# A change to a kernel

A Trainium2 kernel in raw Bass. Each change is traced through the code before it is run; then its result is given, and at the end why.

## The inputs

From the reference program:

~~~python
D_MODEL = 1024
BATCH = 1
SEQ = 256
DEPTH = 2
HEAD_DIM = 64
A_HEADS = 8
A_KV = 2
B_HEADS = 8
B_KV = 2
C_HEADS = 16
D_FF = 2816
GRID_W = 64
Q_BLOCK = 128
WINDOW = 128
NA_KH = 8
NA_KW = 16
ROPE_THETA = 10000.0
EPS = 1e-6
EVEN_IN = (A_HEADS + 2 * A_KV + B_HEADS + 2 * B_KV) * HEAD_DIM
EVEN_OUT = (A_HEADS + B_HEADS) * HEAD_DIM
ODD_IN = 3 * C_HEADS * HEAD_DIM
ODD_OUT = C_HEADS * HEAD_DIM
NEG_INF = -1e30
DEPTH_2 = 1
N_META = 16
BLK = 128
META_BLK = BLK
MLA_HEADS = 6
MLA_Q_RANK = 256
MLA_KV_RANK = 128
MLA_NOPE = 64
MLA_ROPE = 32
MLA_V = 64
DIFF_HEADS = 4
DIFF_QK = 32
DIFF_V = 2 * DIFF_QK
SWA_HEADS = 6
SWA_KV_HEADS = 2
SWA_HD = 64
REL_BUCKETS = 32
REL_MAX_DIST = 128
N_BIAS_HEADS = DIFF_HEADS + SWA_HEADS
D_FF_2 = -(-(8 * D_MODEL) // (3 * 256)) * 256
NEG_INF_2 = -1e30
D_IN = sum(IN_WIDTHS)
IN_OFFSETS = tuple(sum(IN_WIDTHS[:i + 1]) for i in range(len(IN_WIDTHS) - 1))
D_MIX = MLA_HEADS * MLA_V + DIFF_HEADS * DIFF_V + SWA_HEADS * SWA_HD
def setup_inputs(seed=0):
    out = dict(first_inputs(seed))
    for name, value in second_inputs(seed + 1).items():
        if name != "x":
            out[name + "_2"] = value
    return out
def setup_inputs(seed=0):
    import zlib
    import numpy as np
    out = dict(_drawn_inputs(seed))
    spreads = {}
    factors = {'a_q_norm': 5.744,
     'a_k_norm': 6.304,
     'b_sink': 8.0,
     'c_rel_bias': 2.761,
     'attn_norm_2': 3.943,
     'mla_q_norm_2': 8.0,
     'mla_kv_norm_2': 8.0,
     'diff_lambda_2': 64.0,
     'diff_subln_2': 39.177,
     'swa_sinks_2': 43.236,
     'ffn_norm_2': 4.041,
     'final_norm_2': 8.119}
    for name, (base, spread) in spreads.items():
        noise = np.random.default_rng([zlib.crc32(name.encode()), seed]).standard_normal(out[name].shape)
        drawn = base * np.exp(spread * noise) if base else spread * noise
        out[name] = __import__('jax').numpy.asarray(drawn.astype(out[name].dtype))
    for name, factor in factors.items():
        out[name] = (out[name] * factor).astype(out[name].dtype)
    return out
~~~

## The kernel

This version passes the check below. Parts that the changes do not touch are left out, as marked.

~~~python
import math
from contextlib import ExitStack
import numpy as np
import concourse.bass as bass
from concourse import mybir
F32 = mybir.dt.float32
F32R = mybir.dt.float32r
ACT = mybir.ActivationFunctionType
ALU = mybir.AluOpType
AX = mybir.AxisListType
P = 128
D = 1024
SEQ = 256
TT = SEQ // P
KT = D // P
FF = 2816
FT = FF // P
RING = 6
# ... lines 19 to 21 left out
HD = 64
GRID_W = 64
ROWS = SEQ // GRID_W
KH, KW = 8, 16
META = 16
KEYS2 = SEQ + META
KEY_AT = (0, P + META)
META_AT = P
SEEN = (P + META, KEYS2)
NEG = -1e30
THETA = 10000.0
WINDOW = 128
N_BIAS = 10
REACH = KEYS2 - 1
NB_DIST = REACH + SEQ + 1
# ... lines 37 to 43 left out
META_COLS = [(256, 160, 0), (256, 256, 160), (0, 256, 416), (128, 256, 672)]
E_TMP1, E_TMP2, E_KDUP, E_SQ = 1536, 2048, 2560, 3072
S_CQ, S_CKV, S_KR, S_DQ, S_DK, S_DV, S_SQ, S_SK, S_SV = 0, 256, 384, 416, 672, 928, 1184, 1568, 1696
S_Q, S_K, S_V, S_KDUP, S_DO = 1824, 2400, 2976, 3360, 3616
WORK = 3872
M_CKV, M_KR, M_DK, M_DV, M_SK, M_SV, M_K, M_V, M_KDUP = 0, 128, 160, 416, 672, 800, 928, 1504, 1888
MWORK = 2144
MLA_H, NOPE, ROT, QK = 6, 64, 32, 96
DIFF_H, DQK = 4, 32
SWA_H = 6
LAM_INIT = 0.8 - 0.6 * math.exp(-0.3 * 0)
def rope_table(pos, dim):
    inv = np.float32(THETA) ** (-np.arange(0, dim, 2, dtype=np.float32) / np.float32(dim))
    ang = pos.astype(np.float32)[:, None] * inv[None, :]
    c, s = np.cos(ang), np.sin(ang)
    return np.concatenate([c, c], 1), np.concatenate([-s, s], 1)
def t5_bucket(n):
    exact = 16
    nf = np.maximum(n, exact).astype(np.float32)
    large = exact + (np.log(nf / exact) / math.log(128 / exact) * (32 - exact)).astype(np.int32)
    return np.where(n < exact, np.maximum(n, 0), np.minimum(large, 31))
def constant_parts():
    pos = np.arange(SEQ)
    tiles = lambda a: a.reshape(TT, P, -1).transpose(1, 0, 2).reshape(P, -1)
    c1, s1 = rope_table(pos, HD)
    cr, sr = rope_table(pos // GRID_W, HD // 2)
    cc, sc = rope_table(pos % GRID_W, HD // 2)
    c2, s2 = rope_table(pos + META, ROT)
    cm, sm = rope_table(np.arange(META), ROT)
    pad = lambda a: np.concatenate([a, np.zeros((P - META, a.shape[1]), a.dtype)])
    q, k = pos[:, None], pos[None, :]
    band = np.where(np.abs(q - k) <= WINDOW, 0.0, NEG)
    start = np.clip(pos % GRID_W - KW // 2, 0, GRID_W - KW)[:, None]
    near = np.where((k % GRID_W >= start) & (k % GRID_W < start + KW), 0.0, NEG)
# ... lines 78 to 94 stand in the diff
    CONST_AT[_name] = (sum(w for _, w in CONST_AT.values()), _a.shape[1])
N_CONST = sum(w for _, w in CONST_AT.values())
STEPS = [("ffn", 3 * FT), ("even", 12), ("out", KT), ("ffn", 3 * FT), ("ffn", 3 * FT), ("odd", 24),
         ("out", KT), ("ffn", 3 * FT), ("second", 16), ("out", KT), ("ffn", 3 * FT)]
FIRST = [sum(n for _, n in STEPS[:i]) for i in range(len(STEPS))]
BLOCKS = sum(n for _, n in STEPS)
class Unit:
    def __init__(self, u, q, k, base, rows, bias=None, mask=None, sink=None, t=None, v=None,
                 out=None, diff=None):
        self.u, self.q, self.k, self.base, self.rows = u, q, k, base, rows
        self.bias, self.mask, self.sink, self.t, self.v, self.out, self.diff = bias, mask, sink, t, v, out, diff
def make_units():
    u = t = b = 0
    even, odd, second = [], [], []
    for m in range(2):
        for h in range(8):
            even.append(Unit(u, 4 * m + h // 2, 2 * m + h // 4, 64 * (h % 2), HD,
                             mask="band" if m else None, sink=h if m else None, t=t,
                             v=("e", m, h // 4), out=(4 * m + h // 2, h % 2)))
            u, t = u + 1, t + 1
    for h in range(16):
        odd.append(Unit(u, h // 2, h // 2, 64 * (h % 2), HD, bias=b, t=t, v=("o", h),
                        out=(h // 2, h % 2)))
        u, t, b = u + 1, t + 1, b + 1
    for kind, first, n in [("mla", 0, 2), ("diff", 0, 2), ("mla", 2, 2), ("diff", 2, 2), ("swa", 0, 6), ("mla", 4, 2)]:
# ... lines 120 to 136 left out
EVEN_U, ODD_U, SECOND_U = make_units()
LAST_OF_BIAS = {x.bias: x.u for x in ODD_U + SECOND_U if x.bias is not None}
N_BT = 4
N_PB = 3
ALL_UNITS = EVEN_U + ODD_U + SECOND_U
DIFF_BEFORE = [SECOND_U[16].u, SECOND_U[18].u]
# ... lines 143 to 165 left out
    for kind, n in STEPS:
# ... lines 167 to 169 left out
def build(nc, a, out):
    ctx = ExitStack()
    with ctx:
        def sb(name, shape, dt=F32):
            return ctx.enter_context(nc.sbuf_tensor("sb_" + name, shape, dt))
        def sem(name):
            return ctx.enter_context(nc.semaphore(name))
        w_raw = sb("w_raw", [P, RING, BLK])
        w_hi = sb("w_hi", [P, RING, BLK], F32R)
        w_lo = sb("w_lo", [P, RING, BLK], F32R)
# ... lines 180 to 186 left out
        qt = sb("qt", [P, 11, SEQ])
        kt = sb("kt", [P, 10, KEYS2])
        prob = sb("prob", [P, N_PB, TT, KEYS2])
        prob_t = sb("prob_t", [P, 2, 3 * SEQ])
        bias_t = sb("bias_t", [P, N_BT, TT, KEYS2])
# ... lines 192 to 196 left out
        row6 = sb("row6", [P, SEQ])[:, :]
        axial = sb("axial", [P, 4, TT, HD])
        head_gain = sb("head_gain", [P, 2 * HD + 256 + 128 + HD])
        gain_last = qt[:, 0:4, :].rearrange("p a c -> p (a c)")
# ... lines 201 to 208 stand in the diff
        y = ctx.enter_context(nc.psum_tensor("y", [P, 4, 512], F32))
        def const_of(name):
            at, w = CONST_AT[name]
            return const[:, at:at + w]
        def table(name):
            return const_of(name).rearrange("p (t c) -> p t c", t=TT)
        ident = const_of("ident")
# ... lines 216 to 218 left out
        tanhs = flat[:, 2048:2560].rearrange("p (b c) -> p b c", b=2)
        gated = flat[:, 2560:3072].rearrange("p (b c) -> p b c", b=2)
        hidden = flat[:, 3072:3584].rearrange("p (b c) -> p b c", b=2)
        xn = flat[:, 3584:3584 + TT * D].rearrange("p (t c) -> p t c", t=TT)
# ... lines 223 to 228 stand in the diff
        gain_meta = kt[0:META, 6:10, :].rearrange("p a c -> p (a c)")[:, 0:D]
        def out_pair(kind, pair):
            if kind == "odd" and pair < 3:
                return hid_t[:, pair, :, :].rearrange("p s c -> p (s c)")
            if kind == "odd" and pair < 5:
                return out_t[:, pair - 3, :]
            return act_t[:, pair, :]
        def out_of(un):
            return out_pair("odd" if is_odd(un) else None, un.out[0])
        def x_bank(b):
            return x[:, 2 * b:2 * b + 2, :].rearrange("p k c -> p (k c)")
        meta_x, meta_xn = mwork[:, 0:D], mwork[:, D:2 * D]
# ... lines 241 to 252 left out
        loaded = [sem(f"loaded{i}") for i in range(RING)]
        gain_rows_loaded, gain_turned, gain_ready = sem("gain_rows_loaded"), sem("gain_turned"), sem("gain_ready")
        gains_loaded, ones_set = sem("gains_loaded"), sem("ones_set")
        bias_loaded = [sem(f"bias_loaded{i}") for i in range(N_BT)]
        x_loaded, consts_loaded, stored, dist_stored = sem("x_loaded"), sem("consts_loaded"), sem("stored"), sem("dist_stored")
        hi_done, lo_done, block_used = sem("hi_done"), sem("lo_done"), sem("block_used")
        squares, pool_step, rstd_ready, xn_ready = sem("squares"), sem("pool_step"), sem("rstd_ready"), sem("xn_ready")
        x_turned, h_hi, h_split, x_updated = sem("x_turned"), sem("h_hi"), sem("h_split"), sem("x_updated")
        inner_squares, inner_added = sem("inner_squares"), sem("inner_added")
        sums_added, sums_made, mean_ready = sem("sums_added"), sem("sums_made"), sem("mean_ready")
        diag6_ready, row6_made, row6_copied, x_scaled = sem("diag6_ready"), sem("row6_made"), sem("row6_copied"), sem("x_scaled")
        meta_squares, meta_rstd, meta_xn_ready, meta_turned = sem("meta_squares"), sem("meta_rstd"), sem("meta_xn_ready"), sem("meta_turned")
        meta_hi, meta_split, out_squares, out_rstd = sem("meta_hi"), sem("meta_split"), sem("out_squares"), sem("out_rstd")
        half_copied, gu_summed, tanh_done, gated_ready = sem("half_copied"), sem("gu_summed"), sem("tanh_done"), sem("gated_ready")
        hidden_ready, hidden_hi, hidden_split = sem("hidden_ready"), sem("hidden_hi"), sem("hidden_split")
        y_first, dve_step, y_bank = sem("y_first"), sem("dve_step"), sem("y_bank")
        proj_ready, head_sums, head_rstd, prep_done = sem("proj_ready"), sem("head_sums"), sem("head_rstd"), sem("prep_done")
        meta_ready, job_done, job_copied = sem("meta_ready"), sem("job_done"), sem("job_copied")
        scores_ready, max_ready, exp_ready = sem("scores_ready"), sem("max_ready"), sem("exp_ready")
        probs_ready, probs_turned, probs_t_ready = sem("probs_ready"), sem("probs_turned"), sem("probs_t_ready")
# ... lines 273 to 279 stand in the diff
        diff_copied, latent_made = sem("diff_copied"), sem("latent_made")
        latent_copied, pool_kdup, latent_loaded = sem("latent_copied"), sem("pool_kdup"), sem("latent_loaded")
        NORMS = [0, 1, 2, 3, 4, 5, 7, 8]
        INDEX = {j: i for i, j in enumerate(NORMS)}
        GAIN_AT = {0: 0, 3: 1, 1: 2, 4: 3, 2: 4, 5: 5, 6: 6, 7: 8, 8: 7}
        GAIN_COL = {j: KT * (9 if j == 7 else at) for j, at in GAIN_AT.items()}
        FINAL, INNER, META_NORM = 9, 6, 10
        RSTD_COL = {j: 2 * i for j, i in INDEX.items()} | {FINAL: 16, INNER: 18, META_NORM: 20}
        latent_qt, latent_kt = prob_t[:, 0, 0:2 * SEQ], prob_t[:, 1, 0:KEYS2]
# ... lines 289 to 294 left out
        PLAN = [("norm", 0), ("ffn", 0, 0), ("norm", 1), ("mix", 1, "even"), ("norm", 2), ("ffn", 3, 1),
                ("norm", 3), ("ffn", 4, 2), ("norm", 4), ("mix", 5, "odd"), ("norm", 5), ("ffn", 7, 3),
                ("norm", 7), ("mix", 8, "second"), ("norm", 8), ("ffn", 10, 4)]
        MIX = {
            "even": (a["even_w_in"][0], EVEN_GROUPS, a["even_w_out"][0], EVEN_U, 0),
            "odd": (a["odd_w_qkv"][0], ODD_GROUPS, a["odd_w_out"][0], ODD_U, 3),
            "second": (a["w_in_2"][0], IN2_GROUPS, a["w_out_2"][0], SECOND_U, 5),
        }
        LATENT_STEPS = [(2, 2), (2, 3), (3, 0), (3, 1), (3, 2), (3, 3)]
        BIASES = {"odd": (0, 16), "second": (16, N_BIAS)}
# ... lines 305 to 309 left out
        def jobs_of(kind):
            jobs = []
            if kind == "even":
                for m, (q0, k0) in enumerate([(0, 0), (768, 256)]):
                    for c in (0, 2):
                        jobs.append(([(wcol(t, q0 + P * (c + i)), i * SEQ + t * P) for i in range(2) for t in range(TT)],
                                     P, 2 * SEQ, qt[:, 4 * m + c:4 * m + c + 2, :], HD ** -0.5))
                    jobs.append(([(wcol(t, E_KDUP + k0 + P * i), i * SEQ + t * P) for i in range(2) for t in range(TT)],
                                 P, 2 * SEQ, kt[:, 2 * m:2 * m + 2, 0:SEQ], 1.0))
            if kind in ("diff", "swa", "mla"):
# ... lines 320 to 323 left out
                for c in range(0, nq, 2):
                    n = min(2, nq - c)
                    jobs.append(([(wcol(t, q0 + w * (c + i), w), i * SEQ + t * P) for i in range(n) for t in range(TT)],
                                 w, n * SEQ, qt[0:w, cq + c:cq + c + n, :], scale))
                for c in range(nk):
                    src = [(wcol(t, k0 + w * c, w), KEY_AT[t]) for t in range(TT)]
                    src.append((mwork[0:META, m0 + w * c:m0 + w * c + w], META_AT))
                    jobs.append((src, w, KEYS2, kt[0:w, ck + c, :], 1.0))
            return jobs
        JOBS = {}
        n_jobs = 0
        for kind in ("even", "mla", "diff", "swa"):
# ... lines 336 to 341 stand in the diff
            def load(n, slot, src, width):
                if not isinstance(n, int) or n >= RING:
                    sp.wait_ge(lo_done, n - RING + 1)
                dst = w_raw[:, slot, 0:width[0] * width[1]].rearrange("p (k c) -> p k c", k=width[0])
                sp.dma_start(dst, src).then_inc(loaded[slot], 16)
            def ffn_loads(n0, gate, up, down):
# ... lines 348 to 350 left out
                def columns(n, slot, f):
                    load(n, slot % RING, gate_v[:, :, bass.ds(f * P, P)], (KT, P))
                    load(n + 1, (slot + 1) % RING, up_v[:, :, bass.ds(f * P, P)], (KT, P))
                def rows(n, slot, f):
                    src = down[bass.ds(f * P, P), :].rearrange("p (k c) -> p k c", k=1)
                    load(n, slot % RING, src, (1, D))
# ... lines 357 to 364 left out
                with sp.Fori(first, FT // 2 - 2) as i:
# ... lines 366 to 371 left out
                columns(n - 10, n - 10, FT - 3)
                rows(n - 8, n - 8, FT - 4)
                columns(n - 7, n - 7, FT - 2)
# ... lines 375 to 391 stand in the diff
                if step[0] == "ffn":
                    ffn_loads(FIRST[step[1]], *FFN_W[step[2]])
                if step[0] == "mix":
                    w_in, groups, w_out, _, _ = MIX[step[2]]
                    n = FIRST[step[1]]
                    w_in_v = w_in.rearrange("(k p) c -> p k c", p=P)
                    for c0, w in groups:
                        for k in range(0, KT, 2):
# ... lines 400 to 431 stand in the diff
            sp.wait_ge(stored, 16 * TT)
        @block.gpsimd
        def _(pool):
# ... lines 435 to 439 left out
            def sum_inner_squares():
                acc = sq_acc[:, 1, :]
                pool.wait_ge(inner_squares, 2)
                chain(nc.gpsimd.tensor_tensor(acc, inner_sq[:, 0, :], inner_sq[:, 1, :], ALU.add))
                pool.wait_ge(inner_squares, 3)
                chain(nc.gpsimd.tensor_tensor(acc, acc, inner_sq[:, 2, :], ALU.add))
                pool.wait_ge(inner_squares, 4)
                nc.gpsimd.tensor_tensor(acc, acc, inner_sq[:, 3, :], ALU.add).then_inc(inner_added, 1)
            def power(dst, src, rows=P):
                return nc.gpsimd.tensor_tensor(dst, src, minus_half[0:rows, :].broadcast_to([rows, src.shape[1]]), ALU.pow)
            def norm_rstd(j):
# ... lines 451 to 454 left out
                if j == 7:
# ... lines 456 to 460 left out
                    chain(nc.gpsimd.tensor_scalar(m7, m7, 1.0, EPS, ALU.mult, ALU.add))
# ... lines 462 to 469 left out
            def rows_rstd(done, count, rows, c, sem_out):
                pool.wait_ge(done, count)
                chain(nc.gpsimd.tensor_scalar(mean_sq[0:rows, c:c + 1], sq_sum[0:rows, c:c + 1], 1.0 / D, EPS, ALU.mult, ALU.add))
                power(rstd[0:rows, c:c + 1], mean_sq[0:rows, c:c + 1], rows).then_inc(sem_out, 1)
            def head_norm(count, c0, c1, width, rows=P):
                pool.wait_ge(head_sums, count)
                chain(nc.gpsimd.tensor_scalar(hmean[0:rows, c0:c1], hsum[0:rows, c0:c1], 1.0 / width, EPS, ALU.mult, ALU.add))
                nc.gpsimd.tensor_tensor(hrstd[0:rows, c0:c1], hmean[0:rows, c0:c1],
                                        minus_half[0:rows, :].broadcast_to([rows, c1 - c0]), ALU.pow).then_inc(head_rstd, 1)
# ... lines 479 to 491 stand in the diff
                                 (ckv_gain, a["mla_kv_norm_2"][0]), (sub_gain, a["diff_subln_2"][0]),
# ... lines 493 to 503 stand in the diff
                    swapped = g.rearrange("p (a c) -> p a c", a=2)
                    dst = axial[:, 2 * i + 1].rearrange("p t (a c) -> p t a c", a=2)
                    for t in range(TT):
                        for c0, c1 in ((0, 16), (16, 0)):
# ... lines 508 to 523 stand in the diff
            for step in PLAN:
                if step[0] == "norm":
                    norm_rstd(step[1])
# ... lines 527 to 532 stand in the diff
                    pool.dma_start(w_qb, a["mla_w_qb_2"][0].rearrange("(k p) c -> p k c", p=P)).then_inc(latent_loaded, 16)
                    pool.dma_start(w_kvb, a["mla_w_kvb_2"][0]).then_inc(latent_loaded, 16)
                if step[0] == "mix" and step[2] == "even":
                    head_norm(1, 0, 16, HD)
# ... lines 537 to 548 stand in the diff
                            dst = work[:, t, S_KDUP:S_KDUP + 256].rearrange("p (v d c) -> p v d c", v=2, d=2)[:, :, d, :]
                            nc.gpsimd.tensor_copy(dst, work[:, t, S_SK:S_SK + P].rearrange("p (v c) -> p v c", v=2))
                    pool.wait_ge(meta_ready, 4)
                    for d in range(2):
# ... lines 553 to 559 stand in the diff
                rows_rstd(out_squares, t + 1, P, RSTD_COL[FINAL] + t, out_rstd)
        @block.scalar
        def _(act):
            def split_hi(n, slot, loads, w=BLK, first=False):
                act.wait_ge(loaded[slot], 16 * loads)
                if not first:
                    act.wait_ge(block_used, n - RING + 1)
                nc.scalar.activation(w_hi[:, slot, 0:w], w_raw[:, slot, 0:w], ACT.Copy).then_inc(hi_done, 1)
            def split_any(n):
                if n < BLOCKS:
                    split_hi(n, n % RING, n // RING + 1, WIDTH_OF[n], n < RING)
            def norm(j):
# ... lines 572 to 589 left out
                if j == 7:
                    g6 = GAIN_COL[INNER]
                    for b in range(4):
                        for c, k in enumerate((2 * b, 2 * b + 1)):
# ... lines 594 to 600 stand in the diff
                act.wait_ge(meta_turned, 1)
                nc.scalar.activation(meta_v[:, :, 0, :], y[:, 2, 0:KT * META].rearrange("p (k c) -> p k c", k=KT), ACT.Copy).then_inc(meta_hi, 1)
            def final_norm():
                for t in range(TT):
# ... lines 605 to 669 left out
            def copy_jobs(kind, first=0, end=None):
                j0, _ = JOBS[kind]
                for j, (_, rows, w, dst, scale) in list(enumerate(jobs_of(kind)))[first:end]:
                    act.wait_ge(job_done, j0 + j + 1)
                    src = y[0:rows, (j0 + j) % 4, 0:w]
                    if len(dst.shape) == 3:
                        src = src.rearrange("p (a c) -> p a c", a=dst.shape[1])
                    nc.scalar.activation(dst, src, ACT.Copy, scale=scale).then_inc(job_copied, 1)
            def exp(un):
                act.wait_ge(max_ready, un.u + 1)
                b = un.u % N_PB
                plain = un.bias is None and not un.mask
                for t in range(TT):
                    w = width_of(un, t)
                    src = gu[:, un.u % 2, t, 0:w] if plain else prob[:, b, t, 0:w]
                    ins = nc.scalar.activation(prob[:, b, t, 0:w], src, ACT.Exp,
                                               bias=neg_max[:, b, t:t + 1], accum_out=p_sum[:, b, t:t + 1])
# ... lines 687 to 698 left out
            def finish_unit(un):
                if un.diff:
                    act.wait_ge(pv_done, un.t + 1)
                    h = un.diff[0]
                    dst = work[:, :, S_DO + HD * h:S_DO + HD * h + HD]
                    nc.scalar.activation(dst, y[:, 2 + out_bank(un), 0:P].rearrange("p (t c) -> p t c", t=TT), ACT.Copy).then_inc(diff_copied, 1)
# ... lines 705 to 707 left out
            def attention(units):
                for i, un in enumerate(units):
# ... lines 710 to 715 left out
                    if units is SECOND_U and i in (16, 18):
                        pair = (i - 16) // 2
                        act.wait_ge(job_done, n_jobs + pair + 1)
                        nc.scalar.activation(act_t[:, 3 + pair, 0:SEQ], y[:, diff_bank(pair), 0:SEQ], ACT.Copy).then_inc(diff_hi, 1)
# ... lines 720 to 737 left out
            def latent_copy(step):
# ... lines 739 to 745 left out
                else:
# ... lines 747 to 749 left out
                    for w in range(2):
                        src = y[0:rows, 3 * w, 0:384].rearrange("p (h c) -> p h c", h=3)
# ... lines 752 to 756 left out
            def mix(kind, n0):
# ... lines 758 to 761 left out
                for j, (c0, w) in enumerate(groups):
# ... lines 763 to 783 left out
                    if kind == "second":
                        m0, mw, dst = META_COLS[j]
                        nc.scalar.activation(mwork[0:META, dst:dst + mw], y[0:META, 1 + j % 2, 0:mw], ACT.Copy).then_inc(meta_ready, 1)
                if kind == "even":
                    act.wait_ge(lam_sums, 1)
                    nc.scalar.activation(lam_e, lam_s, ACT.Exp).then_inc(lam_exp, 1)
# ... lines 790 to 817 left out
            for at, name in ((1, "mix_norm"), (2, "ffn2_norm")):
                act.dma_start(gain_rows[2 * KT * at:2 * KT * (at + 1), :], a[name].rearrange("l (k p) -> (l k) p", p=P)).then_inc(gains_loaded, 16)
            for at, src in ((6, a["final_norm"]), (7, a["ffn_norm_2"][0]), (8, a["attn_norm_2"][0])):
                act.dma_start(gain_rows[KT * at:KT * (at + 1), :], src.rearrange("(k p) -> k p", p=P)).then_inc(gains_loaded, 16)
# ... lines 822 to 838 left out
        def _(dve):
# ... lines 840 to 860 left out
            def to_x(version, b, scale):
                if version == 0:
                    dve.wait_ge(x_turned, b + 1)
# ... lines 864 to 895 left out
            def add_squares(j):
# ... lines 897 to 902 left out
                nc.vector.tensor_tensor(acc, acc, x_sq[:, 3, :], ALU.add).then_inc(sums_added, 1)
# ... lines 904 to 937 left out
            def add_half(tile, b, w):
                dve.wait_ge(half_copied, tile * 2 + (w + 1))
                nc.vector.tensor_tensor(sums[:, b, w, :], gu[:, b, w, 0:SEQ], halves[:, b, w, :], ALU.add).then_inc(gu_summed, 1)
# ... lines 941 to 943 left out
            def gate(tile, b):
                dve.wait_ge(tanh_done, tile + 1)
                nc.vector.scalar_tensor_tensor(out=gated[:, b, :], in0=tanhs[:, b, :], scalar=1.0, in1=sums[:, b, 0, :],
                                               op0=ALU.add, op1=ALU.mult).then_inc(gated_ready, 1)
# ... lines 948 to 997 left out
            def rope(v, cos, sin, half, outs, tmp1, tmp2):
                rows, tiles, heads, w = v.shape
# ... lines 1000 to 1012 left out
            def head_sums_of(c0, n, s0):
                sums_v = hsum[:, s0:s0 + TT * n].rearrange("p (t h) -> p t h", t=TT)
                nc.vector.tensor_reduce(sums_v, heads_of(c0, n), AX.X, ALU.add).then_inc(head_sums, 1)
# ... lines 1016 to 1077 left out
            def latent_norm(src, count, s0, gain_v, rows, tiles, w):
# ... lines 1079 to 1083 left out
                nc.vector.tensor_reduce(hsum[0:rows, s0:s0 + tiles], prob[0:rows, 0, 0:tiles, 0:w], AX.X, ALU.add).then_inc(head_sums, 1)
# ... lines 1085 to 1109 left out
            def latent_rope():
# ... lines 1111 to 1114 left out
                chain(rope(v, table("cos2"), table("sin2"), 16, [v], tmp1, tmp2))
                one = work[:, :, S_KR:S_KR + ROT].rearrange("p t (h c) -> p t h c", h=1)
                chain(rope(one, table("cos2"), table("sin2"), 16, [one], tmp1[:, :, 0:1], tmp2[:, :, 0:1]))
                m_one = mwork[0:META, M_KR:M_KR + ROT].rearrange("p (t h c) -> p t h c", t=1, h=1)
                cm, sm = const_of("cosm")[0:META, None, :], const_of("sinm")[0:META, None, :]
                chain(rope(m_one, cm, sm, 16, [m_one], tmp1[0:META, 0:1, 0:1], tmp2[0:META, 0:1, 0:1]))
                for i in range(TT):
                    dst = work[:, i, S_K:S_K + MLA_H * QK].rearrange("p (h c) -> p h c", c=QK)[:, :, NOPE:]
                    nc.vector.tensor_copy(dst, one[:, i].broadcast_to([P, MLA_H, ROT]))
                dst = mwork[0:META, M_K:M_K + MLA_H * QK].rearrange("p (h c) -> p h c", c=QK)[:, :, NOPE:]
                nc.vector.tensor_copy(dst, m_one[:, 0].broadcast_to([META, MLA_H, ROT])).then_inc(prep_done, 1)
            def scores(un):
# ... lines 1127 to 1131 left out
                if un.u >= N_PB and ALL_UNITS[un.u - N_PB].diff and not ALL_UNITS[un.u - N_PB].diff[1]:
                    dve.wait_ge(probs_ready, ALL_UNITS[un.u - N_PB + 1].t + 1)
                src = gu[:, un.u % 2, 0, :].rearrange("p (t c) -> p t c", t=TT) if is_odd(un) else gu[:, un.u % 2, :, :]
                if un.bias is None and not un.mask:
# ... lines 1136 to 1142 stand in the diff
                for t in range(TT):
                    w = width_of(un, t)
                    ins = nc.vector.tensor_tensor_reduce(out=prob[:, b, t, 0:w], in0=src[:, t, 0:w], in1=added[:, t, 0:w], scale=1.0, scalar=-3e38,
                                                         op0=ALU.add, op1=ALU.max, accum_out=neg_max[:, b, t:t + 1])
# ... lines 1147 to 1151 left out
                ins.then_inc(max_ready, 1)
            def normalise(un):
                b = un.u % N_PB
                dve.wait_ge(exp_ready, un.u + 1)
                if un.sink is not None:
                    chain(nc.vector.tensor_tensor(p_sum[:, b, :], p_sum[:, b, :], e_sink[:, b, :], ALU.add))
                chain(nc.vector.reciprocal(p_rcp[:, b, :], p_sum[:, b, :]))
                if un.diff and un.diff[1]:
                    chain(nc.vector.tensor_scalar(p_rcp[:, b, :], p_rcp[:, b, :], lam, None, ALU.mult))
                    for t in range(TT):
                        w = width_of(un, t)
                        ins = nc.vector.scalar_tensor_tensor(out=prob[:, b, t, 0:w], in0=prob[:, b, t, 0:w], scalar=p_rcp[:, b, t:t + 1],
                                                             in1=prob[:, (b - 1) % N_PB, t, 0:w], op0=ALU.mult, op1=ALU.add)
# ... lines 1165 to 1172 left out
            def pair_lo(un):
                dve.wait_ge(out_hi, PAIR_NO[un.u] + 1)
                dst = out_of(un)
# ... lines 1176 to 1194 left out
            def to_heads(c, n0):
                dve.wait_ge(block_used, n0 + 9 + c)
                dst = (qt if c % 2 == 0 else kt)[:, c // 2, 0:SEQ]
# ... lines 1198 to 1218 left out
            diff_out = work[:, :, S_DO:S_DO + DIFF_H * HD].rearrange("p t (h c) -> p t h c", c=HD)
            def diff_sums():
                dve.wait_ge(diff_copied, DIFF_H)
                tmp = heads_of(S_CQ, DIFF_H)
# ... lines 1223 to 1225 left out
                nc.vector.tensor_reduce(hsum[:, 8:16].rearrange("p (t h) -> p t h", t=TT), tmp, AX.X, ALU.add).then_inc(head_sums, 1)
            def diff_scale():
                dve.wait_ge(head_rstd, 6)
                rs = hrstd[:, 8:16].rearrange("p (t h) -> p t h", t=TT)
                for i in range(TT):
                    ins = nc.vector.tensor_tensor(diff_out[:, i], diff_out[:, i], rs[:, i, :, None].broadcast_to([P, DIFF_H, HD]), ALU.mult)
                chain(ins)
                for i in range(TT):
                    ins = nc.vector.scalar_tensor_tensor(out=diff_out[:, i], in0=diff_out[:, i], scalar=1.0 - LAM_INIT,
                                                         in1=sub_gain[:, None, :].broadcast_to([P, DIFF_H, HD]), op0=ALU.mult, op1=ALU.mult)
                ins.then_inc(prep_done, 1)
            def diff_lo(i):
                dve.wait_ge(diff_hi, i + 1)
# ... lines 1239 to 1252 stand in the diff
                chain(nc.vector.tensor_scalar(lam, lam, -LAM_INIT, None, ALU.add))
            def mix(kind, n0):
                _, groups, _, units, _ = MIX[kind]
                n = n0 + AHEAD + 4 * len(groups)
# ... lines 1257 to 1259 left out
                if kind == "odd":
# ... lines 1261 to 1265 left out
                if kind == "second":
                    second_groups(n0)
                if kind != "odd":
                    attention(units)
                for k in range(KT - 2):
                    split_any(n)
                    n += 1
                    if kind == "second" and k == 1:
# ... lines 1274 to 1304 left out
        def _(pe):
            def first_transposes():
# ... lines 1307 to 1310 left out
                for b in range(4):
# ... lines 1312 to 1315 left out
                    ins.then_inc(x_turned, 1)
# ... lines 1317 to 1552 left out
            def unit_scores(un):
                b = un.u % 2
                if un.u >= 2:
                    pe.wait_ge(max_ready, un.u - 1)
# ... lines 1557 to 1565 left out
            def odd_chunk(c, n0):
# ... lines 1567 to 1569 left out
                if c < 2:
                    pe.wait_ge(proj_ready, MIX["odd"][4] + c + 1)
# ... lines 1572 to 1580 left out
            def odd_scores(pair):
                pe.wait_ge(qk_ready, 2 * pair + 2)
                units = ODD_U[2 * pair:2 * pair + 2]
                for un in units:
                    pe.wait_ge(max_ready, un.u - 1)
# ... lines 1586 to 1592 left out
            def odd_turn(un):
                pe.wait_ge(probs_ready, un.t + 1)
                pe.wait_ge(probs_t_ready, un.t - 1 if un.u - ODD_U[0].u >= 2 else ODD_U[0].t)
                for c in range(2):
                    for t in range(TT):
                        at = c * SEQ + t * P
# ... lines 1599 to 1626 left out
            def turn_probs(un):
# ... lines 1628 to 1631 left out
                if un.u < SECOND_U[0].u:
                    for c in range(2):
                        for t in range(TT):
                            at = c * SEQ + t * P
# ... lines 1636 to 1642 left out
            def values_of(un, c):
                kind, *z = un.v
                c0, m0 = {"e": (640 + 768 * z[0], 0), "o": (0, 0), "d": (S_DV, M_DV), "s": (S_SV, M_SV),
                          "m": (S_V, M_V)}[kind]
                c0, m0 = c0 + HD * z[-1], m0 + HD * z[-1]
                return work[:, c, c0:c0 + HD] if c < 2 else mwork[0:META, m0:m0 + HD]
            def values(un):
                pe.wait_ge(probs_t_ready, un.t + 1)
                bank = 2 + out_bank(un)
# ... lines 1652 to 1673 left out
            for un in ALL_UNITS:
                if un.u in DIFF_BEFORE:
                    pair = DIFF_BEFORE.index(un.u)
                    diff_bank_wait[pair] = last_user[BANK_NO["diff", pair] % 2]
# ... lines 1678 to 1680 left out
                bank = out_bank(un)
                waits = []
                if un.diff or un.out[1] == 0:
                    if bank in last_user:
                        waits.append(last_user[bank])
# ... lines 1686 to 1690 left out
            def attention(units, jobs):
                turned = None
                for i, un in enumerate(units):
# ... lines 1694 to 1705 left out
                    if units is SECOND_U and i in (16, 18):
                        pair = (i - 16) // 2
                        pe.wait_ge(prep_done, 5)
                        pe.wait_ge(*diff_bank_wait[pair])
                        for t in range(TT):
                            ins = nc.tensor.transpose(y[:, diff_bank(pair), t * P:(t + 1) * P], wcol(t, S_DO + pair * P), ident)
# ... lines 1712 to 1718 stand in the diff
                ins.then_inc(dist_done, 1)
            def meta_transposes():
                pe.wait_ge(meta_xn_ready, 1)
                for k in range(KT):
                    ins = nc.tensor.transpose(y[:, 2, k * META:(k + 1) * META], meta_xn[0:META, k * P:(k + 1) * P], ident[0:META, 0:META])
                ins.then_inc(meta_turned, 1)
            def mix(kind, n0, j):
                _, groups, _, units, _ = MIX[kind]
                project(kind, n0, j)
                if kind != "odd":
# ... lines 1729 to 1733 left out
                if kind == "even":
                    pe.wait_ge(dist_ready, 1)
# ... lines 1736 to 1780 left out
def kernel(**inputs):
# ... lines 1782 to 1785 left out
    const, onehot = constants()
# ... lines 1787 to 1794 left out
~~~

## The check

Each version is built for the chip and then run in the instruction-level simulator with its race detector on. The run must end, and the outputs must be finite and agree with the reference within bounds. A version can fail by a data race, a semaphore race, a deadlock, NaN or inf, wrong values, a read of memory that it has not written, or a refusal by the build. The simulator fills memory that was never written with NaN and refuses most reads of bytes that still belong to an earlier tile.

## Change 1, to the kernel above

~~~diff
--- before.py
+++ after.py
@@ -78,17 +78,19 @@
     meta = np.zeros((SEQ, META))
     keys2 = lambda a: np.concatenate([a[:, :P], meta, a[:, P:]], 1)
     causal = keys2(np.where(k <= q, 0.0, NEG))
-    window = keys2(np.where((k <= q) & (q - k < WINDOW), 0.0, NEG))
     return {
         "ident": np.eye(P), "cos1": tiles(c1), "sin1": tiles(s1),
         "cosa": tiles(np.concatenate([cr, cc], 1)), "sina": tiles(np.concatenate([sr, sc], 1)),
         "cos2": tiles(c2), "sin2": tiles(s2), "cosm": pad(cm), "sinm": pad(sm),
-        "band": tiles(band), "near": near[:P], "causal": tiles(causal), "window": tiles(window),
+        "band": tiles(band), "near": near[:P, :GRID_W], "causal": tiles(causal),
     }
 def constants():
     parts = constant_parts()
-    onehot = np.zeros((32, NB_DIST))
-    onehot[t5_bucket(REACH - np.arange(NB_DIST)), np.arange(NB_DIST)] = 1.0
+    dist = REACH - np.arange(NB_DIST)
+    onehot = np.zeros((32, 2 * NB_DIST))
+    onehot[t5_bucket(dist), np.arange(NB_DIST)] = 1.0
+    onehot[:DIFF_H, NB_DIST:] = np.where(dist >= 0, 0.0, NEG)
+    onehot[DIFF_H:N_BIAS, NB_DIST:] = np.where((dist >= 0) & (dist < WINDOW), 0.0, NEG)
     return (np.concatenate(list(parts.values()), 1).astype(np.float32), onehot.astype(np.float32))
 CONST_AT = {}
 for _name, _a in constant_parts().items():
@@ -201,8 +203,9 @@
         w_qb = qt[:, 5:10, :].rearrange("p a c -> p (a c)")[:, 0:2 * MLA_H * QK].rearrange("p (k c) -> p k c", k=2)
         w_kvb = kt[:, 4:7, :].rearrange("p a c -> p (a c)")[:, 0:MLA_H * 128]
         onehot = qt[0:32, 0:3, :].rearrange("p a c -> p (a c)")[:, 0:NB_DIST + N_BIAS]
-        dist_bias = kt[0:N_BIAS, 0:2, :].rearrange("p a c -> p (a c)")[:, 0:NB_DIST]
-        dist_dram = nc.dram_tensor("dist_dram", [N_BIAS, NB_DIST], F32, kind="Internal").ap()
+        far_mask = qt[0:N_BIAS, 3:6, :].rearrange("p a c -> p (a c)")[:, 0:NB_DIST]
+        dist_bias = kt[0:N_BIAS, 0:4, :].rearrange("p (s a) c -> p s (a c)", s=2)[:, :, 0:NB_DIST]
+        dist_dram = nc.dram_tensor("dist_dram", [N_BIAS, 2, NB_DIST], F32, kind="Internal").ap()
         near_dram = nc.dram_tensor("near_dram", [16, GRID_W, 2 * ROWS - 1, GRID_W], F32, kind="Internal").ap()
         far_dram = nc.dram_tensor("far_dram", [N_BIAS, SEQ, KEYS2], F32, kind="Internal").ap()
         gu = ctx.enter_context(nc.psum_tensor("gu", [P, 2, 2, 512], F32))
@@ -223,6 +226,8 @@
         x_sq = flat[:, 3584:5632].rearrange("p (b c) -> p b c", b=4)
         rstd_row = flat[:, 6016:6272]
         sq_acc = flat[:, 6272:7296].rearrange("p (b c) -> p b c", b=2)
+        near_rows = bias_t[:, :, :, :].rearrange("p b t c -> p (b t c)")[:, 0:4 * (2 * ROWS - 1) * GRID_W].rearrange(
+            "p (h r c) -> p h r c", h=4, r=2 * ROWS - 1)
         x_rows = bias_t[:, :, :, :].rearrange("p b t c -> p (b t c)")[:, 0:TT * D].rearrange("p (t c) -> p t c", t=TT)
         inner_sq = flat[:, 0:2048].rearrange("p (b c) -> p b c", b=4)
         diag6 = prob[:, 2, 0, 0:SEQ]
@@ -273,7 +278,8 @@
         pv_done, out_hi, out_split = sem("pv_done"), sem("out_hi"), sem("out_split")
         last_gain_loaded = sem("last_gain_loaded")
         qk_ready, odd_row_made, odd_row_copied = sem("qk_ready"), sem("odd_row_made"), sem("odd_row_copied")
-        bias_ready, lam_sums, lam_exp, dist_done, dist_ready = sem("bias_ready"), sem("lam_sums"), sem("lam_exp"), sem("dist_done"), sem("dist_ready")
+        near_gathered, near_masked, near_stored = sem("near_gathered"), sem("near_masked"), sem("near_stored")
+        lam_sums, lam_exp, dist_done, dist_ready = sem("lam_sums"), sem("lam_exp"), sem("dist_done"), sem("dist_ready")
         tables_ready, diff_hi, diff_split = sem("tables_ready"), sem("diff_hi"), sem("diff_split")
         row_made, row_copied, scaled = sem("row_made"), sem("row_copied"), sem("scaled")
         expanded, ident_loaded = sem("expanded"), sem("ident_loaded")
@@ -336,6 +342,7 @@
             n = len(jobs_of(kind))
             JOBS[kind] = (n_jobs, n)
             n_jobs += n
+        N_CONSTS = 14
         block = ctx.enter_context(nc.Block())
         @block.sync
         def _(sp):
@@ -375,17 +382,6 @@
                 columns(n - 5, n - 5, FT - 1)
                 for f in (3, 2, 1):
                     rows(n - f, n - f, FT - f)
-            def load_bias(b):
-                if b >= N_BT:
-                    sp.wait_ge(max_ready, LAST_OF_BIAS[b - N_BT] + 1)
-                for i in range(2):
-                    if b < 16:
-                        dst = bias_t[GRID_W * i:GRID_W * (i + 1), b % N_BT, :, 0:SEQ]
-                        src = bass.AP(near_dram.tensor, (b * GRID_W * (2 * ROWS - 1) + ROWS - 1 - i) * GRID_W,
-                                      [[(2 * ROWS - 1) * GRID_W, GRID_W], [-2 * GRID_W, TT], [1, SEQ]])
-                    else:
-                        dst, src = bias_t[:, b % N_BT, i, :], far_dram[b - 16, i * P:(i + 1) * P, :]
-                    sp.dma_start(dst, src).then_inc(bias_loaded[b % N_BT], 16)
             for t in range(TT):
                 sp.dma_start(x_rows[:, t, :], a["x"][0, t * P:(t + 1) * P, :]).then_inc(x_loaded, 16)
             for step in PLAN:
@@ -400,32 +396,13 @@
                             load(n, n % RING, w_in_v[:, k:k + 2, c0:c0 + w], (2, w))
                             n += 1
                     if step[2] == "odd":
-                        sp.wait_ge(expanded, 16 * (2 * ROWS - 1 + 2))
-                        for b in range(N_BT):
-                            load_bias(b)
                         for pair in range(ODD_PAIRS):
                             for c0 in (pair * P, D + pair * P):
                                 load(n, n % RING, w_in_v[:, :, c0:c0 + P], (KT, P))
                                 n += 1
-                            if pair >= 3:
-                                for b in (2 * pair - 2, 2 * pair - 1):
-                                    load_bias(b)
-                        for k in range(2):
-                            load(n, n % RING, w_out[k * P:(k + 1) * P, :].rearrange("p (k c) -> p k c", k=1), (1, D))
-                            n += 1
-                        for b in (14, 15):
-                            load_bias(b)
-                    if step[2] == "second":
-                        sp.wait_ge(expanded, 16 * (2 * ROWS - 1 + 3))
-                        b0, n_bias = BIASES[step[2]]
-                        for b in range(b0, b0 + N_BT):
-                            load_bias(b)
-                    for k in range(2 if step[2] == "odd" else 0, KT):
+                    for k in range(KT):
                         load(n, n % RING, w_out[k * P:(k + 1) * P, :].rearrange("p (k c) -> p k c", k=1), (1, D))
                         n += 1
-                    if step[2] == "second":
-                        for b in range(b0 + N_BT, b0 + n_bias):
-                            load_bias(b)
             for t in range(TT):
                 sp.wait_ge(xn_ready, t + 1)
                 sp.dma_start(out[0, t * P:(t + 1) * P, :], xn[:, t, :]).then_inc(stored, 16)
@@ -479,13 +456,31 @@
             def expand_biases():
                 pool.wait_ge(dist_ready, 1)
                 pool.dma_start(dist_dram, dist_bias).then_inc(dist_stored, 16)
-                for r in range(2 * ROWS - 1):
-                    src = bass.AP(a["c_rel_bias"].tensor, (KH - ROWS + r) * 31 + KW - 1, [[15 * 31, 16], [-1, GRID_W], [1, GRID_W]])
-                    pool.dma_start(near_dram[:, :, r, :], src).then_inc(expanded, 16)
                 pool.wait_ge(dist_stored, 16)
                 for at, key, n in ((KEY_AT[0], 0, P), (KEY_AT[1], P, P), (META_AT, -META, META)):
-                    src = bass.AP(dist_dram.tensor, REACH + key, [[NB_DIST, N_BIAS], [-1, SEQ], [1, n]])
+                    table_at = 0 if at == META_AT else NB_DIST
+                    src = bass.AP(dist_dram.tensor, table_at + REACH + key, [[2 * NB_DIST, N_BIAS], [-1, SEQ], [1, n]])
                     pool.dma_start(far_dram[:, :, at:at + n], src).then_inc(expanded, 16)
+            def near_table():
+                pool.wait_ge(x_turned, 4)
+                pool.wait_ge(consts_loaded, 16 * N_CONSTS)
+                n_rows = 2 * ROWS - 1
+                for g in range(2):
+                    if g:
+                        pool.wait_ge(near_stored, 32 * g)
+                    for i in range(2):
+                        for r in range(n_rows):
+                            src = bass.AP(a["c_rel_bias"].tensor, (8 * g + 4 * i) * 15 * 31 + (KH - ROWS + r) * 31 + KW - 1,
+                                          [[-1, GRID_W], [15 * 31, 4], [1, GRID_W]])
+                            pool.dma_start(near_rows[GRID_W * i:GRID_W * (i + 1), :, r, :], src).then_inc(near_gathered, 16)
+                    pool.wait_ge(near_gathered, 16 * 2 * n_rows * (g + 1))
+                    rows = near_rows.rearrange("p h r c -> p (h r) c")
+                    mask = const_of("near")[:, None, :].broadcast_to([P, 4 * n_rows, GRID_W])
+                    nc.gpsimd.tensor_tensor(rows, rows, mask, ALU.add).then_inc(near_masked, 1)
+                    pool.wait_ge(near_masked, g + 1)
+                    for i in range(2):
+                        dst = near_dram[8 * g + 4 * i:8 * g + 4 * i + 4].rearrange("h q r c -> q h (r c)")
+                        pool.dma_start(dst, near_rows[GRID_W * i:GRID_W * (i + 1)].rearrange("p h r c -> p h (r c)")).then_inc(near_stored, 16)
             def load_constants():
                 pool.dma_start(const[:, P:], a["const"][:, P:]).then_inc(consts_loaded, 16)
                 for dst, src in [(q_gain, a["a_q_norm"][0]), (k_gain, a["a_k_norm"][0]), (cq_gain, a["mla_q_norm_2"][0]),
@@ -493,11 +488,12 @@
                                  (sinks[:, 0:8], a["b_sink"][0]), (sinks[:, 8:14], a["swa_sinks_2"][0]),
                                  (lam_in, a["diff_lambda_2"][0].rearrange("a b -> (a b)"))]:
                     pool.dma_start(dst, src[None, :].broadcast_to([P, src.shape[0]])).then_inc(consts_loaded, 16)
-                for dst, src in [(meta_x[0:META, :], a["meta_tokens_2"]), (onehot[:, 0:NB_DIST], a["onehot"]), (onehot[:, NB_DIST:], a["rel_bias_2"])]:
+                for dst, src in [(meta_x[0:META, :], a["meta_tokens_2"]), (onehot[:, 0:NB_DIST], a["onehot"][:, 0:NB_DIST]),
+                                 (far_mask, a["onehot"][0:N_BIAS, NB_DIST:]), (onehot[:, NB_DIST:], a["rel_bias_2"])]:
                     pool.dma_start(dst, src).then_inc(consts_loaded, 16)
                 pool.dma_start(gain_meta, a["attn_norm_2"][0][None, :].broadcast_to([META, D])).then_inc(consts_loaded, 16)
             def axial_tables():
-                pool.wait_ge(consts_loaded, 16 * 13)
+                pool.wait_ge(consts_loaded, 16 * N_CONSTS)
                 sina = table("sina").rearrange("p t (a c) -> p t a c", a=2)
                 for i, g in enumerate((q_gain, k_gain)):
                     nc.gpsimd.tensor_tensor(axial[:, 2 * i], table("cosa"), g[:, None, :].broadcast_to([P, TT, HD]), ALU.mult)
@@ -508,16 +504,21 @@
                             ins = nc.gpsimd.tensor_tensor(dst[:, t, :, c0:c0 + 16], sina[:, t, :, c0:c0 + 16],
                                                           swapped[:, :, c1:c1 + 16], ALU.mult)
                 ins.then_inc(tables_ready, 1)
-            def biases(b0, n):
+            def load_biases(b0, n):
+                pool.wait_ge(expanded, 16 * 3)
+                pool.wait_ge(near_stored, 64)
                 for b in range(b0, b0 + n):
-                    pool.wait_ge(bias_loaded[b % N_BT], 32 * (b // N_BT + 1))
-                    if b < 16:
-                        mask = const_of("near")[:, None, :].broadcast_to([P, TT, SEQ])
-                    else:
-                        mask = table("causal" if b < 16 + DIFF_H else "window")
-                    w = SEQ if b < 16 else KEYS2
-                    tile = bias_t[:, b % N_BT, :, 0:w]
-                    nc.gpsimd.tensor_tensor(tile, tile, mask, ALU.add).then_inc(bias_ready, 1)
+                    if b >= N_BT:
+                        pool.wait_ge(max_ready, LAST_OF_BIAS[b - N_BT] + 1)
+                    for i in range(2):
+                        if b < 16:
+                            dst = bias_t[GRID_W * i:GRID_W * (i + 1), b % N_BT, :, 0:SEQ]
+                            src = bass.AP(near_dram.tensor, (b * GRID_W * (2 * ROWS - 1) + ROWS - 1 - i) * GRID_W,
+                                          [[(2 * ROWS - 1) * GRID_W, GRID_W], [-2 * GRID_W, TT], [1, SEQ]])
+                        else:
+                            dst = bias_t[:, b % N_BT, i, 0:SEEN[i]]
+                            src = far_dram[b - 16, i * P:(i + 1) * P, 0:SEEN[i]]
+                        pool.dma_start(dst, src).then_inc(bias_loaded[b % N_BT], 16)
             nc.gpsimd.memset(minus_half, -0.5)
             nc.gpsimd.memset(ones, 1.0).then_inc(ones_set, 1)
             chain(nc.gpsimd.memset(meta_t[:, KT * 2 * META:].bitcast(F32), 0.0))
@@ -527,6 +528,7 @@
                 if step == ("norm", 0):
                     load_constants()
                     axial_tables()
+                    near_table()
                     rows_rstd(meta_squares, 1, META, RSTD_COL[META_NORM], meta_rstd)
                 if step == ("norm", 5):
                     pool.wait_ge(x_updated, 4 * 6)
@@ -537,12 +539,12 @@
                     head_norm(2, 16, 20, HD)
                     expand_biases()
                 if step[0] == "mix" and step[2] == "odd":
-                    biases(*BIASES["odd"])
+                    load_biases(*BIASES["odd"])
                 if step[0] == "mix" and step[2] == "second":
                     head_norm(3, 0, 2, 256)
                     head_norm(4, 2, 4, 128)
                     head_norm(5, 4, 5, 128, META)
-                    biases(BIASES["second"][0], N_BT)
+                    load_biases(BIASES["second"][0], N_BT)
                     pool.wait_ge(proj_ready, 9)
                     for t in range(TT):
                         for d in range(2):
@@ -553,7 +555,7 @@
                         dst = mwork[0:META, M_KDUP:M_KDUP + 256].rearrange("p (v d c) -> p v d c", v=2, d=2)[:, :, d, :]
                         ins = nc.gpsimd.tensor_copy(dst, mwork[0:META, M_SK:M_SK + P].rearrange("p (v c) -> p v c", v=2))
                     ins.then_inc(pool_kdup, 1)
-                    biases(BIASES["second"][0] + N_BT, N_BIAS - N_BT)
+                    load_biases(BIASES["second"][0] + N_BT, N_BIAS - N_BT)
                     head_norm(6, 8, 16, HD)
             pool.dma_start(gain_last, a["final_norm_2"][None, :].broadcast_to([P, D])).then_inc(last_gain_loaded, 16)
             for t in range(TT):
@@ -594,7 +596,7 @@
                             ins = nc.scalar.activation(inner_sq[:, b, c * SEQ:(c + 1) * SEQ], x[:, k, :], ACT.Square, scale=gain_t[:, g6 + k:g6 + k + 1])
                         ins.then_inc(inner_squares, 1)
             def meta_square():
-                act.wait_ge(consts_loaded, 16 * 13)
+                act.wait_ge(consts_loaded, 16 * N_CONSTS)
                 c = RSTD_COL[META_NORM]
                 nc.scalar.activation(meta_xn[0:META, :], meta_x[0:META, :], ACT.Square, accum_out=sq_sum[0:META, c:c + 1]).then_inc(meta_squares, 1)
             def meta_to_hi():
@@ -1136,7 +1138,7 @@
                     nc.vector.tensor_reduce(neg_max[:, b, :], src[:, :, 0:SEQ], AX.X, ALU.max, negate=True).then_inc(max_ready, 1)
                     return
                 if un.bias is not None:
-                    dve.wait_ge(bias_ready, un.bias + 1)
+                    dve.wait_ge(bias_loaded[un.bias % N_BT], 32 * (un.bias // N_BT + 1))
                     added = bias_t[:, un.bias % N_BT, :, :]
                 else:
                     added = table(un.mask)
@@ -1239,14 +1241,16 @@
                 nc.vector.tensor_tensor(act_t[:, 3 + i, SEQ:], y[:, diff_bank(i), 0:SEQ], act_t[:, 3 + i, 0:SEQ].bitcast(F32),
                                         ALU.subtract).then_inc(diff_split, 1)
             def sinks_lambda_distances():
-                dve.wait_ge(consts_loaded, 16 * 13)
+                dve.wait_ge(consts_loaded, 16 * N_CONSTS)
                 nc.vector.tensor_scalar(neg_sinks, sinks, -1.0, None, ALU.mult)
                 lp = lam_in.rearrange("p (a s c) -> p a s c", a=2, s=2)
                 chain(nc.vector.tensor_tensor(lam_prod.rearrange("p (a c) -> p a c", a=2), lp[:, :, 0, :], lp[:, :, 1, :], ALU.mult))
                 nc.vector.tensor_reduce(lam_s, lam_prod.rearrange("p (a c) -> p a c", a=2), AX.X, ALU.add).then_inc(lam_sums, 1)
                 dve.wait_ge(dist_done, 1)
-                nc.vector.tensor_copy(dist_bias[:, 0:512], y[0:N_BIAS, 3, :])
-                nc.vector.tensor_copy(dist_bias[:, 512:], y[0:N_BIAS, 1, 0:NB_DIST - 512]).then_inc(dist_ready, 1)
+                for c0, c1, bank in ((0, 512, 3), (512, NB_DIST, 1)):
+                    nc.vector.tensor_copy(dist_bias[:, 0, c0:c1], y[0:N_BIAS, bank, 0:c1 - c0])
+                    ins = nc.vector.tensor_tensor(dist_bias[:, 1, c0:c1], y[0:N_BIAS, bank, 0:c1 - c0], far_mask[:, c0:c1], ALU.add)
+                ins.then_inc(dist_ready, 1)
             def finish_lambda():
                 dve.wait_ge(lam_exp, 1)
                 chain(nc.vector.tensor_tensor(lam, lam_e[:, 1:2], lam_e[:, 0:1], ALU.subtract))
@@ -1712,7 +1716,7 @@
                         ins.then_inc(job_done, 1)
                 values(turned)
             def distance_biases():
-                pe.wait_ge(consts_loaded, 16 * 13)
+                pe.wait_ge(consts_loaded, 16 * N_CONSTS)
                 pe.wait_ge(x_updated, 4 * INDEX[1] + 4)
                 for i, (c, w) in enumerate(((0, 512), (512, NB_DIST - 512))):
                     ins = nc.tensor.matmul(y[0:N_BIAS, 3 - 2 * i, 0:w], onehot[:, NB_DIST:], onehot[:, c:c + w], start=True, stop=True)
~~~

### Trace

**Step 1. Hunks.**
1. Constants: `window` goes, `near` shrinks to [128, 64], `onehot` becomes [32, 2*NB_DIST] with mask rows.
2. SBUF/DRAM: `far_mask` on qt slots 3:6; `dist_bias` on kt 0:4; `dist_dram` [10, 2, 528].
3. `near_rows` on bias_t.
4. Semaphores `near_gathered`, `near_masked`, `near_stored` arrive; `bias_ready` goes.
5. `N_CONSTS = 14`.
6. SP: `load_bias` and the `expanded` waits go; w_out loads become one loop.
7. Pool: `expand_biases` has two planes; `near_table` is new.
8. `load_constants` gains one DMA; `axial_tables` waits 14.
9. `biases` becomes `load_biases`, issuing DMAs.
10. Plan calls change.
11. ACT, DVE and PE wait on 14; DVE waits `bias_loaded`; DVE writes two planes.

**Step 2. Constant count.** `load_constants` issues one for `const`, eight in the gain/sink/lambda list (q, k, cq, ckv, sub, two sinks, lam), four in the next loop and one `gain_meta`: 14. The old count was 13. The printed waits all use `N_CONSTS`.

**Step 3. Distance masks.** NB_DIST = 271 + 256 + 1 = 528, `dist[j] = 271 - j`. The source for key k and query q is j = 271 + k - q, so dist = q - k. Rows 0..3 get `dist >= 0`; rows 4..9 also get `dist < 128`. The removed tables had the same conditions, with `b < 16 + DIFF_H` choosing causal. Do metas stay unmasked? `table_at = 0 if at == META_AT` picks plane 0, and the old `meta` columns were zeros. The head stride `2 * NB_DIST` matches [10, 2, 528]. Largest j is 271+128+127 = 526, smallest 271-16-255 = 0. All stay in one plane.

**Step 4. SBUF behind them.** `far_mask` takes 528 of 768 columns from slot 3, so it touches slot 5 columns 0..15, where `w_qb` starts. Does the weight load meet it? That load stands near `norm 5`, after `pool.wait_ge(x_updated, 4 * 6)`, long after the mask's use. Even jobs write `qt[:, 2:4]` and `qt[:, 4:6]` from ACT. These need `job_done`, and PE has `pe.wait_ge(dist_ready, 1)` in the even mix. The DVE mask reads precede the `dist_ready` increment on the same FIFO engine. The line order in that region is partly left out, but y banks 1 and 3 are reused by the jobs, which is what that wait protects.

`dist_bias` now covers kt slots 0:4: kt rows are 272 wide, two make 544, and 528 fit. `gain_meta` is at 6:10 and `w_kvb` at 4:7, both clear. The even kt jobs come third (`kt[:, 0:2]`) and sixth (`kt[:, 2:4]`), both from ACT in order. Whatever wait guards the third against the `dist_dram` store also precedes the sixth; the guard's own line is left out. Slots 2:4 are therefore no more exposed than slots 0:2.

**Step 5. DVE operands.** `tensor_tensor(dist_bias[:, 1, c0:c1], y[...], far_mask[...], ADD)` has one PSUM and one SBUF input, starting at partition 0. The Trainium skill's PSUM page permits at most one tensor input from PSUM, so this is legal. Widths are 512 and 16, and the banks 3 and 1 match PE's `3 - 2 * i`. The increment is on the last instruction, and none reads an earlier one's output.

**Step 6. `near_table`, first trip g = 0.** `near_rows` needs 4*7*64 = 1792 columns of bias_t's 2176, over `x_rows`. Are x rows still being read? `pool.wait_ge(x_turned, 4)` follows all four transpose groups. Source for g=0, i=0, r=0: 4*31 + 15 = 139, down 63 to 76: in range. For the last head, 15, and r = 6: 6975 + 310 + 15 + 63 = 7363 < 7440. Shapes are [64, 4, 64] on both sides.

Fourteen gathers give 224, and the wait is 16*2*7*1 = 224, the full total. The DMA page's warning about a shared semaphore concerns partial counts; here every DMA in flight is counted. The Pool add is fp32 in SBUF, then `near_masked` is waited before the stores read it.

**Step 7. g = 1.** `pool.wait_ge(near_stored, 32)` needs both stores of g = 0, so the regather cannot overwrite unread rows. The gather wait is 448. Final `near_stored` is 64. Heads: half i carries 8g+4i..+3, which the store writes to `near_dram[8 * g + 4 * i : ...]` as [64, 4, 448]. All 16 heads are covered.

**Step 8. Mask values.** Is one 64-column mask enough? The old mask depended on `pos % 64` for the query and `k % 64` for the key. Partition 64i+q uses near[64i+q], equal for both i. Each of the seven row blocks gets the same mask, and a bias tile joins four consecutive blocks, so the sum is unchanged.

**Step 9. `load_biases`.** It waits `expanded` 48 (three DMAs now) and `near_stored` 64, which also frees bias_t from `near_rows`. b = 0..3 load without a `max_ready` wait. b = 4 waits for the last user of bias 0; b = 15 for that of 11; b = 16 for that of 12. DVE waits `32 * (b // 4 + 1)`: b=0 gives 32, b=15 128, b=25 (slot 1) 224. Each slot gets two DMAs per load, and a reload is issued only after its user's `max_ready`, so counts cannot mix.

**Step 10. Deadlock.** Pool could stall where units need it. In the odd mix it blocks up to bias 11's unit; the removed `biases` blocked on loads with the same condition. In second, loads 16..19 need odd units only, before `proj_ready`. Loads 20..25 need up to bias 21, the second swa unit (index 13), while `head_norm(6)` serves the wait at index 16. No cycle arises. `near_table` needs only transposes and constants, neither waiting on a later Pool step.

**Step 11. Narrow far tiles.** `0:SEEN[i]` gives 144 and 272. The DVE reads `added[:, t, 0:w]` with `width_of(un, t)`, whose body is left out. KEY_AT and SEEN describe exactly the causally visible columns, and nothing printed reads wider. Odd tiles load all 256 columns.

**Step 12. SP.** The order of weight blocks is unchanged: sixteen pair loads, then k = 0..7. No printed line still uses `bias_ready` or `window`.

**Step 13. Forecast.** No fault was found. The riskiest new access is the gather into `near_rows` over `x_rows`, closed by `pool.wait_ge(x_turned, 4)`; its later reuse is closed by `pool.wait_ge(near_stored, 64)`. Remaining doubt lies in the omitted guards on kt and in `width_of`. The version should pass.

Verdict before the run: it passes the check (chance of passing: 86 in 100).

### Result

The version was refused by the build.

~~~text
ValueError: I-671: neuron-cc cannot compile the DMA traced at kernel.py:475. Its source access pattern on in_c_rel_bias is [[-1, 64], [465, 4], [1, 64]] ([step, count] in elements, after Bass reshaped it to match the other side), starting at element 139. Dim 0 has a step of -1, and only a later dim may step backwards through DRAM. Issue one DMA for each step of dim 0, or copy in forward order and reorder afterwards (a matmul with a flipped identity reverses the partitions of finite values).
  line 1797, in kernel: r = run_bass_kernel_spmd(nc, [arrays], core_ids=[0])
~~~

## Trying a fix

The build refuses the gather in `near_table`. Its source starts at (KH - ROWS) * 31 + KW - 1 = 139, so this is g = i = r = 0, and the pattern [[-1, 64], [465, 4], [1, 64]] is the one the change wrote. The new destination `near_rows` puts queries on partitions, hence on dim 0, so the source's step of -1 moved there. The removed gather into `near_dram[:, :, r, :]` had heads on dim 0 and -1 on dim 1, which is allowed. Step 6 checked only range and shape. A repair must reverse the queries behind a forward dim 0, then bring them forward into SBUF for the mask. Staging unmasked rows in `near_dram` does this with seven gathers; one DMA per query would need far more. The other printed negative steps stand on dim 1.

~~~diff
--- before.py
+++ after.py
@@ -466,13 +466,15 @@
                 pool.wait_ge(consts_loaded, 16 * N_CONSTS)
                 n_rows = 2 * ROWS - 1
+                for r in range(n_rows):
+                    src = bass.AP(a["c_rel_bias"].tensor, (KH - ROWS + r) * 31 + KW - 1, [[15 * 31, 16], [-1, GRID_W], [1, GRID_W]])
+                    pool.dma_start(near_dram[:, :, r, :], src).then_inc(near_gathered, 16)
+                pool.wait_ge(near_gathered, 16 * n_rows)
                 for g in range(2):
                     if g:
                         pool.wait_ge(near_stored, 32 * g)
                     for i in range(2):
-                        for r in range(n_rows):
-                            src = bass.AP(a["c_rel_bias"].tensor, (8 * g + 4 * i) * 15 * 31 + (KH - ROWS + r) * 31 + KW - 1,
-                                          [[-1, GRID_W], [15 * 31, 4], [1, GRID_W]])
-                            pool.dma_start(near_rows[GRID_W * i:GRID_W * (i + 1), :, r, :], src).then_inc(near_gathered, 16)
-                    pool.wait_ge(near_gathered, 16 * 2 * n_rows * (g + 1))
+                        src = near_dram[8 * g + 4 * i:8 * g + 4 * i + 4].rearrange("h q r c -> q h (r c)")
+                        pool.dma_start(near_rows[GRID_W * i:GRID_W * (i + 1)].rearrange("p h r c -> p h (r c)"), src).then_inc(near_gathered, 16)
+                    pool.wait_ge(near_gathered, 16 * (n_rows + 2 * (g + 1)))
                     rows = near_rows.rearrange("p h r c -> p (h r) c")
                     mask = const_of("near")[:, None, :].broadcast_to([P, 4 * n_rows, GRID_W])
~~~

Every source in `near_table` now has a forward dim 0: 465 in the gathers, 448 in the loads. The waits count whole totals, 112 after seven gathers, then 144 and 176 after each pair of loads, so masked stores overwrite only rows already read. The risk is a second fault hidden by the refusal, in the reuse of kt and qt or in the left-out `width_of`; the patched lines reuse patterns that stood before. Chance of passing: 82 in 100.

The patched version passed the check.

The pass confirms that the patched gathers and loads build, and that the check accepts their order; the patched version was not run on a chip. The patch cures the fault. It gives up the direct gather into `near_rows`: all rows are first staged unmasked in `near_dram`. "Step 6 checked only range and shape" is too narrow: it also checked the `x_turned` wait and gather count. "patterns that stood before" holds for the gather; the load reverses the change's own store. "A repair must" is too strong: the message also allows one DMA for each step of dim 0, or a forward copy that is reordered afterwards.

## Why change 1 failed

The message states the deciding rule: dim 0 may not step backwards through DRAM, and only a later dim may. Before the change, the gather into `near_dram[:, :, r, :]` was protected by its layout: the head index led with a forward step and the reversed query index stood second.

On a chip. The build refuses this version, so no program exists and nothing reaches a chip.

The trace in hindsight. Step 6 went wrong. It worked out "4*31 + 15 = 139, down 63 to 76: in range" and ended that paragraph with "Shapes are [64, 4, 64] on both sides." For the source pattern it tested bounds and shapes, and so took a negative leading step to be as acceptable as one further in.

The diff showed the difference. The removed gather had `[-1, GRID_W]` second, the new one has it first. The other backward steps printed, in the `dist_dram` source and in the `near_dram` source of `load_biases`, are also in dim 1. That comparison marks the access as a new form, though it does not by itself state the rule.

Step 13 ranked the same gather as the riskiest access, but for its overlap with `x_rows`, and closed it with a wait, which says nothing about whether the access pattern is legal. For the version as traced, the counts of 14 constants, 224 and 448 gather increments, and a final `near_stored` of 64 hold on recount. In the patched version the `near_gathered` waits become 112, 144 and 176; the other two counts stand.

To carry over. When a change writes a DRAM access pattern or reorders its dims, for instance so that partitions lead on the SBUF side, check the sign of dim 0's step: a backward step that builds in a later dim is refused in dim 0.
